# A change to a kernel

A Trainium2 kernel in Tile. Each change is traced through the code before it is run; then its result is given, and at the end why.

## The inputs

From the reference program:

~~~python
D_MODEL = 2048
BATCH = 1
SEQ = 512
DEPTH = 1
DEC_BATCH = 8
DEC_SEQ = 4
PAST_LEN = 2048
PAGE_SIZE = 128
POOL_WIDTH = D_MODEL // 2
POOL_WINDOWS = (2, 4, 8, 16)
POOL_GROUPS = len(POOL_WINDOWS)
POOL_GROUP_DIM = POOL_WIDTH // POOL_GROUPS
POOL_STATE = max(POOL_WINDOWS) - 1
N_HEADS = 16
HEAD_DIM = 64
N_KV_HEADS = 4
GQA = N_HEADS // N_KV_HEADS
ATT_WIDTH = N_HEADS * HEAD_DIM
KV_WIDTH = N_KV_HEADS * HEAD_DIM
N_KV_ROWS = 4
N_KV_PROJ = 6
BLOCK = 64
TOP_N = 16
WINDOW = 512
Q_BLOCK = 64
N_ATT_GATES = 3
SSM_WIDTH = D_MODEL // 2
SSM_GROUP_DIM = 16
SSM_GROUPS = SSM_WIDTH // SSM_GROUP_DIM
SSM_STATE = 64
DT_MIN = 0.001
DT_MAX = 0.1
N_BRANCH = 3
EPS = 1e-6
NEG = -1e30
FORCE = 1e4
IN_SPLITS = (POOL_WIDTH, POOL_WIDTH, ATT_WIDTH, N_KV_PROJ * KV_WIDTH, N_HEADS * N_ATT_GATES,
             ATT_WIDTH, SSM_WIDTH, SSM_WIDTH, N_BRANCH * D_MODEL)
D_IN = sum(IN_SPLITS)
IN_OFFSETS = tuple(int(v) for v in np.cumsum(IN_SPLITS)[:-1])
~~~

The reference program's inputs, by name, type and shape:

~~~text
x_prompt: float32 [1, 512, 2048]
x_sample: float32 [8, 4, 2048]
cache_kv: float32 [1, 160, 128, 4, 4, 64]
page_table: int32 [8, 16]
state_win_kv: float32 [1, 8, 512, 2, 4, 64]
state_pool: float32 [1, 8, 15, 1024]
state_ssm: float32 [1, 8, 2, 64, 64]
g_pre: float32 [1, 2048]
g_post: float32 [1, 2048]
w_in: float32 [1, 2048, 13872]
w_pool: float32 [1, 4, 256, 256]
pool_scale: float32 [1, 1024]
pe_cmp: float32 [1, 2, 64, 64]
w_phi: float32 [1, 2, 64, 64, 64]
lam_re: float32 [1, 64, 64]
lam_im: float32 [1, 64, 64]
log_step: float32 [1, 64]
b_re: float32 [1, 64, 64, 16]
b_im: float32 [1, 64, 64, 16]
c_re: float32 [1, 64, 16, 64]
c_im: float32 [1, 64, 16, 64]
d_skip: float32 [1, 1024]
w_glu: float32 [1, 1024, 1024]
w_br_pool: float32 [1, 1024, 2048]
w_br_nsa: float32 [1, 1024, 2048]
w_br_ssm: float32 [1, 1024, 2048]
w_out: float32 [1, 2048, 2048]
~~~

## The kernel

This version passes the check below. Parts that the changes do not touch are left out, as marked.

~~~python
from contextlib import ExitStack
import numpy as np
import concourse.bass as bass
import concourse.tile as tile
from concourse import bacc, mybir
from concourse._compat import with_exitstack
from concourse.bass_utils import run_bass_kernel_spmd
F32 = mybir.dt.float32
F32R = mybir.dt.float32r
I32 = mybir.dt.int32
AF = mybir.ActivationFunctionType
OP = mybir.AluOpType
# ... lines 13 to 16 left out
TP = 512
NB = 8
TS = 4
TOK = TP + NB * TS
HALF = TOK // 2
NEG = -1e30
EPS = 1e-6
NPAGE = 16
NPOOL = 160
def tiles(kind, *r):
    return [(kind, i) for i in range(*r)]
M_LIST = (tiles("su", 8) + tiles("pu", 8) + tiles("ag", 1) + tiles("kv", 12) + tiles("q", 8)
          + tiles("az", 8) + tiles("pz", 8) + tiles("sz", 8) + tiles("mg", 48))
def unit_list():
    units = []
    for n, (kind, i) in enumerate(M_LIST):
        units += [("in", n, 0), ("in", n, 1)]
        if kind == "pu" and i % 2:
            units.append(("pool", i // 2))
# ... lines 36 to 40 left out
UNITS = unit_list()
@with_exitstack
def kernel_body(ctx, tc, a):
    nc = tc.nc
    pe, dve, act, pool, sp = nc.tensor, nc.vector, nc.scalar, nc.gpsimd, nc.sync
    ctx.enter_context(tc.manual_schedule())
    def P(name, bufs=1, **kw):
        return tc.tile_pool(name=name, bufs=bufs, **kw)
    def R(name, bufs=1):
        return tc.tile_pool(name=name, bufs=bufs, side="right")
    dram = ctx.enter_context(P("dram", space=DR))
    consts = ctx.enter_context(P("consts"))
    wraw_p = ctx.enter_context(P("wraw", 3))
    wsp_p = ctx.enter_context(P("wsp", 4))
    ev_p = ctx.enter_context(P("ev", 2))
    psd = ctx.enter_context(P("psd", 3, space=PS))
    psb = ctx.enter_context(P("psb", 2, space=PS))
    def bank(tag, bufs):
        return psb.tile([128, 512], F32, name=tag, tag=tag, bufs=bufs)
    def drt(name, shape):
        return dram.tile(shape, F32, name=name)
    gates = drt("gates", [48, 128, TOK])
    zsil = {k: drt(k + "_sil", [8, 128, TOK]) for k in ("az", "pz", "sz")}
    ypool = drt("ypool", [8, 128, TOK])
    yatt = drt("yatt", [8, 128, TOK])
    yssm = drt("yssm", [8, 128, TOK])
# ... lines 67 to 72 left out
    qd = drt("qd", [8, 128, TOK])
    kdr = drt("kdr", [2, 2, 128, TOK])
# ... lines 75 to 77 left out
    x_p = xs.enter_context(P("x"))
    ident = consts.tile([128, 128], F32, name="ident")
    rstd = consts.tile([128, TOK], F32, name="rstd")
    gpre = consts.tile([128, 16], F32, name="gpre")
    gpost = consts.tile([128, 16], F32, name="gpost")
    pscale = consts.tile([128, 8], F32, name="pscale")
# ... lines 84 to 106 stand in the diff
        pe.matmul(ps, lhsT=l, rhs=xh, start=False, stop=False)
        pe.matmul(ps, lhsT=h, rhs=xl, start=False, stop=stop)
    deferred = []
    def later(fn):
# ... lines 111 to 184 stand in the diff
    KCP = kc_p.tile([128, 2, 17], F32, name="kcp")
    VNEW = kc_p.tile([32, 2, 2, 128], F32, name="vnew")
    QB = kc_p.tile([128, 2, 8, 4, 2, 4], F32, name="qbd")
    KN = kc_p.tile([128, 2, 2, 32], F32, name="kn")
    GQ = kc_p.tile([128, 4, 48], F32, name="gq")
    done = set()
    sub = {}
    def cols(hf):
        return slice(hf * HALF, (hf + 1) * HALF)
    def scaled(out, hf, ps):
        dve.tensor_tensor(out[:, cols(hf)], ps[:, :HALF], rstd[:, cols(hf)], op=OP.mult)
    def ev_tile(name, dt=F32, bufs=None):
        return ev_p.tile([128, TOK], dt, name=name, **({"bufs": bufs} if bufs else {}))
    def ev_kv(i, hf, ps, st):
        kind, p = divmod(i, 2)
        if hf == 0:
            st["t"] = ev_tile("e0")
        t = st["t"]
        scaled(t, hf, ps)
# ... lines 204 to 206 left out
        if kind in (2, 4):
            later(lambda: sp.dma_start(kdr[(kind - 2) // 2, p], t))
            done.add(("kv", i))
            return
        def tr():
            b = bank("o", 1)
# ... lines 213 to 215 left out
        def fin(b):
            v = ev_tile("e1")[:, :512]
            if kind < 2:
                act.activation(v.rearrange("q (h t k e) -> q t k h e", h=2, t=4, k=2),
                               b.rearrange("q (t k h e) -> q t k h e", t=4, k=2, h=2), AF.Copy)
            else:
                act.activation(v, b, AF.Copy)
            def st1():
                if kind >= 2:
                    sp.dma_start(vdr[(kind - 3) // 2, p].rearrange("q t c -> q (t c)"), v)
                    return
                for dh in range(2):
                    sp.dma_start(kvn[kind, dh, :, :, p * 64:(p + 1) * 64].rearrange("t q c -> q t c"),
                                 v[:, dh * 256:(dh + 1) * 256].rearrange("q (t c) -> q t c", t=4))
            later(st1)
            if kind >= 2:
                b2 = bank("o", 1)
                pe.transpose(b2[:32, :128], t[:, 512:544], ident)
                later(lambda: act.activation(VNEW[:, (kind - 3) // 2, p, :], b2[:32, :128], AF.Copy))
            done.add(("kv", i))
        later(tr)
    def ev_q(i, hf, ps, st):
        if hf == 0:
            st["t"] = ev_tile("e0")
        t = st["t"]
        scaled(t, hf, ps)
# ... lines 242 to 244 left out
    def ev_ag(i, hf, ps, st):
        if hf == 0:
            st["t"] = ev_tile("e0")
        t = st["t"]
        scaled(t, hf, ps)
# ... lines 250 to 252 left out
        act.activation(s[:48], t[:48], AF.Tanh, scale=0.5)
        dve.tensor_scalar(s[:48], s[:48], 0.5, 0.5, op0=OP.mult, op1=OP.add)
        def tr():
# ... lines 256 to 258 left out
            b = bank("o", 1)
            for qt in range(4):
                pe.transpose(b[:, qt * 48:(qt + 1) * 48], s[:48, qt * 128:(qt + 1) * 128], ident[:48, :48])
            later(lambda: act.activation(GQ, b[:, :192].rearrange("q (t c) -> q t c", t=4), AF.Copy))
            done.add("ag")
        later(tr)
    def ev_silu(kind, i, hf, ps, st):
        if hf == 0:
            st["t"] = ev_tile("e0")
        t = st["t"]
        scaled(t, hf, ps)
# ... lines 270 to 272 left out
        act.activation(s, t, AF.Tanh, scale=0.5)
        def fin():
            dve.scalar_tensor_tensor(t, s, 1.0, t, op0=OP.add, op1=OP.mult)
            later(lambda: sp.dma_start(zsil[kind][i], t))
        later(fin)
    def ev_mg(i, hf, ps, st):
        if hf == 0:
            st["t"] = ev_tile("e0")
        t = st["t"]
        scaled(t, hf, ps)
# ... lines 283 to 285 left out
        act.activation(s, t, AF.Tanh, scale=0.5)
        later(lambda: sp.dma_start(gates[i], s))
    def ev_su(i, hf, ps, st):
        if hf == 0:
            st["t"] = ev_tile("e0")
        t = st["t"]
        v = t[:, :512].rearrange("q (j m) -> q m j", j=8)
        n0 = HALF // 8
        if hf == 0:
            dve.tensor_tensor(v[:, :n0], ps[:, :HALF].rearrange("q (m j) -> q m j", j=8),
                              rstd[:, :HALF].rearrange("q (m j) -> q m j", j=8), op=OP.mult)
            return
        n1 = 64 - n0
        dve.tensor_tensor(v[:, n0:], ps[:, :n1 * 8].rearrange("q (m j) -> q m j", j=8),
                          rstd[:, HALF:512].rearrange("q (m j) -> q m j", j=8), op=OP.mult)
        dve.tensor_tensor(t[:, 512:].rearrange("q (t b) -> q b t", t=4),
                          ps[:, n1 * 8:HALF].rearrange("q (b t) -> q b t", b=8),
                          rstd[:, 512:].rearrange("q (b t) -> q b t", b=8), op=OP.mult)
        def fin():
# ... lines 305 to 308 left out
            done.add(("su", i))
        later(fin)
    PD = {}
    def ev_pu(i, hf, ps, st):
        pp = sub["pp"]
        w = (2, 4, 8, 16)[i // 2]
        if hf == 0:
            e = st["e"] = pp.tile([128, 527], F32, name="pe_p")
            es = st["es"] = pp.tile([128, 8, 19], F32, name="pe_s")
            sp.dma_start(es[:, :, 0:15], a["poolT"][i])
            dve.memset(e[:, :15], 0.0)
            dve.tensor_tensor(e[:, 15:15 + HALF], ps[:, :HALF], rstd[:, :HALF], op=OP.mult)
            return
        e, es = st["e"], st["es"]
        dve.tensor_tensor(e[:, 15 + HALF:], ps[:, :512 - HALF], rstd[:, HALF:512], op=OP.mult)
        dve.tensor_tensor(es[:, :, 15:], ps[:, 512 - HALF:HALF].rearrange("q (b t) -> q b t", b=8),
                          rstd[:, 512:].rearrange("q (b t) -> q b t", b=8), op=OP.mult)
# ... lines 326 to 333 left out
        bufs = [(sA, cA), (sB, cB)]
        n = 0
        while k < w:
# ... lines 337 to 344 left out
        dve.scalar_tensor_tensor(o[:, 15:], cur[:, 15:], 1.0 / w, e[:, 15:], op0=OP.mult, op1=OP.subtract)
        dve.scalar_tensor_tensor(co[:, :, 15:], cs[:, :, 15:], 1.0 / w, es[:, :, 15:],
                                 op0=OP.mult, op1=OP.subtract)
        h = pp.tile([128, TOK], F32R, name="pdh", bufs=2)
        l = pp.tile([128, TOK], F32R, name="pdl", bufs=2)
        act.activation(h[:, :512], o[:, 15:], AF.Copy)
        act.activation(h[:, 512:].rearrange("q (b t) -> q b t", b=8), co[:, :, 15:], AF.Copy)
        dve.tensor_tensor(l[:, :512], o[:, 15:], h[:, :512].bitcast(F32), op=OP.subtract)
        dve.tensor_tensor(l[:, 512:].rearrange("q (b t) -> q b t", b=8), co[:, :, 15:],
                          h[:, 512:].bitcast(F32).rearrange("q (b t) -> q b t", b=8), op=OP.subtract)
        PD[i] = (h, l)
    EV = {"kv": ev_kv, "q": ev_q, "ag": ev_ag, "su": ev_su, "pu": ev_pu, "mg": ev_mg,
          "az": lambda *v: ev_silu("az", *v), "pz": lambda *v: ev_silu("pz", *v),
# ... lines 358 to 386 stand in the diff
                h, l = (whi.pop(v), wlo.pop(v)) if half else (whi[v], wlo[v])
                for k in range(8):
                    kk = (v - u + half) * 8 + k
                    mm3(ps[:, :HALF], h[:, k], l[:, k], XH[kk][:, c], XL[kk][:, c], kk == 0, kk == 15)
        step(u, mms, lambda: EV[kind](i, half, ps, st))
    def pool_unit(u, gi):
        for md in range(2):
            ps2 = [psum(), psum()]
            def mms():
                h, l = whi[u], wlo[u]
                for hf in range(2):
                    for k in range(2):
                        xh, xl = PD[2 * gi + k]
                        mm3(ps2[hf][:, :HALF], h[:, 2 * md + k], l[:, 2 * md + k], xh[:, cols(hf)],
                            xl[:, cols(hf)], k == 0, k == 1)
            if md == 0:
                step(u, mms, None)
            else:
                mms()
            t = ev_tile("e0")
            for hf in range(2):
                dve.tensor_scalar(t[:, cols(hf)], ps2[hf][:, :HALF], pscale[:, 2 * gi + md:2 * gi + md + 1], None,
                                  op0=OP.mult)
            later(lambda t=t, i=2 * gi + md: sp.dma_start(ypool[i], t))
        whi.pop(u), wlo.pop(u)
    IDX = consts.tile([128, 128], I32, name="idx")
    PT = consts.tile([1, 128], I32, name="ptrow")
# ... lines 414 to 419 left out
            pool.indirect_dma_start(out=dst, out_offset=None, in_=a[table],
                                    in_offset=bass.IndirectOffsetOnAxis(ap=IDX[:, col:col + 1], axis=0))
    def make_idx():
        pi = consts.tile([128, 1], I32, name="pidx")
        pool.iota(pi, pattern=[[0, 1]], base=0, channel_multiplier=1)
        pf = consts.tile([128, 1], F32, name="pidxf")
# ... lines 426 to 432 stand in the diff
    def g_compress():
        with ExitStack() as s:
            cp = s.enter_context(R("cmp"))
            wphi = cp.tile([128, 2, 32, 64], F32, name="wphi")
            sp.dma_start(wphi, a["wphi"])
            ca_s = ExitStack()
            cap = ca_s.enter_context(R("ca", 2))
            jobs = [(b, k) for b in range(8) for k in range(2)]
            tiles = {}
            def fetch(n, pages):
                if n >= len(jobs):
                    return
                b, k = jobs[n]
                if n not in tiles:
# ... lines 447 to 455 stand in the diff
                for d0, d1, pgs in ((0, 16, (0, 8)), (16, 32, (8, 16))):
                    fetch(n + 1, range(*pgs))
                    for d in range(d0, d1):
                        for kv2 in range(2):
                            pe.matmul(acc_b[kv2 * 64:(kv2 + 1) * 64, :64], lhsT=wphi[:, k, d, :],
                                      rhs=t[:, :, kv2, d], start=(d == 0), stop=(d == 31))
                    yield
                act.activation(KC[:, k, b, :], acc_b[:, :64], AF.Copy)
# ... lines 464 to 466 left out
    def g_compress_prompt():
        while not all(("kv", i) in done for i in range(4)):
            yield
        yield
        with ExitStack() as s:
            cp = s.enter_context(R("cmpp"))
# ... lines 473 to 484 left out
            for k in range(2):
                b_ = bank("s", 2)
# ... lines 487 to 493 left out
                act.activation(KCP[:, k, :], b_[:, :17], AF.Copy)
                dve.tensor_scalar(KCP[:, k, :16], KCP[:, k, :16], KCP[:, k, 16:17], None, op0=OP.add)
                dve.tensor_scalar(KC[:, k], KC[:, k], KCP[:, k, 16:17], None, op0=OP.add)
    def g_ssm():
        while ("su", 7) not in done:
            yield
        s = ExitStack()
        sq = s.enter_context(R("ssm"))
        SH = sq.tile([128, 2, 32, 73], F32, name="sh")
        AR = sq.tile([128, 2, 32, 9], F32, name="apow")
        BB = sq.tile([128, 2, 32, 16], F32, name="bb")
        CC = sq.tile([128, 2, 32, 16], F32, name="cc")
        S2 = sq.tile([128, 2, 32, 8], F32, name="s2")
        X = [sq.tile([128, 8, 80], F32, name=f"x{i}") for i in range(2)]
# ... lines 508 to 514 left out
        pq = pr_s.enter_context(R("ssmp"))
# ... lines 516 to 589 left out
        dve.reciprocal(den, den)
# ... lines 591 to 597 left out
        tt(t1, t1, t2, op=OP.subtract)
# ... lines 599 to 601 left out
        def cmul(o_r, o_i, xr_, xi_, yr_, yi_, t):
            tt(o_r, xr_, yr_, op=OP.mult)
            tt(t, xi_, yi_, op=OP.mult)
            tt(o_r, o_r, t, op=OP.subtract)
# ... lines 606 to 615 left out
        A8 = sq.tile([128, 2, 2, 32], F32, name="a8")
# ... lines 617 to 622 left out
        def load_x(i):
            x = X[i % 2]
            gs = slice(8 * i, 8 * i + 8)
# ... lines 626 to 634 left out
        wp = wk_s.enter_context(R("ssmw", 2))
        load_x(0)
        W = {}
        def make_w(i):
            if i >= 8:
                return
            g = slice(4 * i, 4 * i + 4)
            w = wp.tile([128, 2, 4, 8, 16], F32, name="w")
            pr_, pi_ = AR[:, 0, g, 7::-1], AR[:, 1, g, 7::-1]
            for e, r_, x1, x2, op in ((dve, 0, 0, 1, OP.subtract), (pool, 1, 1, 0, OP.add)):
# ... lines 645 to 652 left out
        for n in range(10):
            i = n - 2
            if i >= 0:
                for r_ in range(2):
                    v = B2.pop((i, r_))[:, :288].rearrange("q (g c) -> q g c", g=4)
                    act.activation(SH[:, r_, 4 * i:4 * i + 4, 9:73], v[:, :, 0:64], AF.Copy)
                    act.activation(S2[:, r_, 4 * i:4 * i + 4, :], v[:, :, 64:72], AF.Copy)
            i = n - 1
            if 0 <= i < 8:
                x = X[i % 2]
                m1 = wp.tile([128, 2, 4, 128], F32, name="m1")
                for r_ in range(2):
                    act.activation(m1[:, r_].rearrange("q g n -> q (g n)"), B1.pop((i, r_)), AF.Copy)
                for r_ in range(2):
                    b = bank("s", 2)
# ... lines 668 to 673 left out
            if n < 8:
                w = W.pop(n)
                for r_ in range(2):
                    b = bank("t", 2)
# ... lines 678 to 680 left out
                    B1[n, r_] = b
                make_w(n + 1)
                if n < 7:
                    load_x(n + 1)
            yield
        wk_s.close()
# ... lines 687 to 694 stand in the diff
                t2_ = rp.tile([128, 2, 32], F32, name="t2")
                m(t1_, A8[:, 0], prev, op=OP.mult)
                m(t2_, A8[:, 1], prev[:, ::-1], op=OP.mult)
# ... lines 698 to 703 stand in the diff
        for r_ in range(2):
            a4r = AR[:, 0, :, 4:5].to_broadcast([128, 32, 8])
            a4i = AR[:, 1, :, 4:5].to_broadcast([128, 32, 8])
            m(t1_[:, r_], a4r, h0v[:, r_], op=OP.mult)
            m(t2_[:, r_], a4i, h0v[:, 1 - r_], op=OP.mult)
            m(t1_[:, r_], t1_[:, r_], t2_[:, r_], op=OP.subtract if r_ == 0 else OP.add)
# ... lines 710 to 718 left out
        yp = yk_s.enter_context(R("ssmy", 1))
# ... lines 720 to 727 left out
        def make_u(i):
            if i >= 8:
                return
            g = slice(4 * i, 4 * i + 4)
# ... lines 732 to 734 left out
            for e, r_, x1, x2, op in ((dve, 0, cr_, nci, OP.add), (pool, 1, nci, cr_, OP.subtract)):
# ... lines 736 to 740 left out
            for k in range(2):
                q = slice(64 * k, 64 * k + 64)
# ... lines 743 to 746 left out
        for n in range(11):
            i = n - 3
            if 0 <= i < 8:
                ys = yp.tile([128, 8, 72], F32, name="ys")
                for h in range(2):
                    act.activation(ys[:, h::2], YB.pop((i, h))[:, :288].rearrange("q (g n) -> q g n", g=4),
                                   AF.Copy)
                def st(i=i, ys=ys):
                    gs = slice(8 * i, 8 * i + 8)
                    sp.dma_start(y_p[:, :, gs, :].rearrange("l c g m -> (l c) g m"), ys[:, :, 8:72])
                    sp.dma_start(y_s[:, :, gs, :].rearrange("l c g b -> (l c) g b"), ys[0:64, :, 0:8])
                later(st)
            i = n - 2
            if 0 <= i < 8:
                x, u = X[i % 2], U.pop(i)
                for pr2 in range(2):
                    b = YB[i, pr2] = bank("s", 2)
# ... lines 764 to 768 left out
                for g2 in range(4):
                    for r_ in range(2):
                        for pr2 in range(2):
                            q = slice(pr2 * 64, pr2 * 64 + 64)
# ... lines 773 to 777 left out
            if 0 <= i < 8:
                load_x(i)
                ks = yp.tile([128, 128], F32, name="ks", bufs=2)
                act.activation(ks, KB.pop(i)[:, :128], AF.Copy)
# ... lines 782 to 789 left out
            if i < 8:
                u = U[i]
                b = KB[i] = bank("t", 2)
# ... lines 793 to 803 left out
    def g_prompt():
        while not all(("q", i) in done for i in range(8)):
            yield
        s = ExitStack()
        ap_ = s.enter_context(R("pat", 3))
        VN = ap_.tile([128, 4, 2, 2, 128], F32, name="vn", bufs=1)
        qs_s = ExitStack()
        qp = qs_s.enter_context(R("qt"))
# ... lines 812 to 814 left out
        def load_q():
            t = qp.tile([128, 512], F32, name="qt", bufs=4)
            sp.dma_start(t, qd[len(QT), :, :512])
            QT.append(t)
# ... lines 819 to 835 left out
        for k in range(2):
            q = slice(64 * k, 64 * k + 64)
# ... lines 838 to 843 left out
        b = bank("t", 2)
# ... lines 845 to 847 left out
        sc = bank("s", 2)
# ... lines 849 to 857 left out
        for pg in range(8):
            p, g = divmod(pg, 4)
            for k in range(2):
                q = slice(64 * k, 64 * k + 64)
# ... lines 862 to 872 left out
        dve.tensor_tensor(pc, pc, mx[:, :, :, None].to_broadcast([128, 4, 16, 8]), op=OP.subtract)
        act.activation(pc, pc, AF.Exp, scale=0.125)
        dve.tensor_reduce(sm, pc, axis=AX.X, op=OP.add)
        dve.reciprocal(sm, sm)
# ... lines 877 to 880 left out
        b = bank("t", 2)
# ... lines 882 to 885 left out
        act.activation(pct, b, AF.Copy)
# ... lines 887 to 890 left out
        hs = [slice(0, 64), slice(64, 128)]
# ... lines 892 to 896 left out
        def make_ks(p, br, k):
# ... lines 898 to 900 left out
            act.activation(h, t, AF.Copy)
            dve.tensor_tensor(l, t, h.bitcast(F32), op=OP.subtract)
            KS[br, k] = (h, l)
        def make_qs(pg):
            QS[pg] = []
            for k in range(2):
                t = dup(qd[pg, hs[k], :512])
                q = ap_.tile([128, 512], F32R, name=f"qs{k}", bufs=2)
                act.activation(q, t, AF.Copy)
                o = hs[1]
                dve.tensor_tensor(q[o], t[o], q[o].bitcast(F32), op=OP.subtract)
                QS[pg].append(q)
        make_qs(0)
        for n in range(4):
            make_ks(0, *divmod(n, 2))
        yield
        items = [(pg, it, n == 0, n == 4) for pg in range(8) for n, it in enumerate(L)]
        ob = {}
        st = {}
        def do_s(n):
            pg, it, _, _ = items[n]
            st[n] = [bank("s", 2) for k in range(2)]
            for br, qt, off in it:
                nk = (qt + 1) * 128
                for k in range(2):
                    for j in range(2):
                        pe.matmul(st[n][k][:, off:off + nk], lhsT=QS[pg][k][:, qt * 128:(qt + 1) * 128],
                                  rhs=KS[br, k][j][:, :nk], start=(j == 0), stop=(j == 1))
        def do_soft(n):
            pg, it, _, _ = items[n]
# ... lines 931 to 934 left out
            for k in range(2):
# ... lines 936 to 942 left out
                for j, (br, qt, off) in enumerate(it):
                    nk = (qt + 1) * 128
                    act.activation(pt[:, off:off + nk], b[:, off:off + nk], AF.Exp, scale=0.125,
                                   bias=m_[:, k, j:j + 1], accum_out=s_[:, k, j:j + 1])
# ... lines 947 to 974 left out
        def do_pv(n):
            pg, it, first, last = items[n]
# ... lines 977 to 995 left out
        at = lambda i: seq[i] if 0 <= i < len(seq) else None
# ... lines 997 to 1018 left out
    def g_decode():
# ... lines 1020 to 1089 left out
        act.activation(pc, pc, AF.Exp, scale=0.125)
# ... lines 1091 to 1114 left out
        act.activation(pct.rearrange("q r n -> q (r n)"), b[:32], AF.Copy)
# ... lines 1116 to 1122 left out
        O = bank("o", 1)
# ... lines 1124 to 1131 left out
        eb = bank("s", 2)
# ... lines 1133 to 1137 left out
        ss_ = s.enter_context(R("ds", 2))
        jobs = [(r, br) for r in range(4) for br in range(2)]
        S, ready, freed = {}, set(), [0]
        def s_gen():
            for n, (r, br) in enumerate(jobs):
                nch = 4 if br == 0 else 1
                nk = nch * 512
                while freed[0] < n - 3:
# ... lines 1146 to 1148 left out
                for c in range(nch):
                    b = bank("s", 2)
                    for b2 in range(2):
                        t = kt.pop((r, c if br == 0 else 4, b2))
# ... lines 1153 to 1158 left out
                    if c == 0:
                        bn = bank("t", 2)
# ... lines 1161 to 1172 left out
                    else:
                        act.activation(t_s[:, :512], b, AF.Copy)
# ... lines 1175 to 1179 left out
                def soft1(t_s=t_s, mx_=mx_, sm_=sm_):
                    dve.tensor_reduce(mx_, t_s, axis=AX.X, op=OP.max)
                    dve.tensor_scalar(mx_, mx_, -0.125, None, op0=OP.mult)
                    act.activation(t_s, t_s, AF.Exp, scale=0.125, bias=mx_, accum_out=sm_)
                def soft2(t_s=t_s, sm_=sm_, n=n, r=r, br=br):
                    dve.reciprocal(sm_, sm_)
# ... lines 1186 to 1189 left out
        def p_gen():
            prev, ptn = None, None
            for n, (r, br) in enumerate(jobs):
                nch = 4 if br == 0 else 1
                nk = nch * 512
                for c in range(nch):
                    while c == 0 and n not in ready and prev is None:
# ... lines 1197 to 1199 left out
                    while True:
                        go = n in ready
                        if go:
                            b = bank("t", 2)
# ... lines 1204 to 1206 left out
                            if c == 0:
                                bq = bank("s", 2)
# ... lines 1209 to 1211 left out
                        if prev is not None:
# ... lines 1213 to 1218 left out
                    act.activation(pt, b, AF.Copy)
                    if c == 0:
                        ptn = dp.tile([32, 128], F32, name="dptn")
                        act.activation(ptn, bq[:32, :128], AF.Copy)
                    prev = (n, c, pt, ptn if c == 0 else None)
            pv(*prev)
        def pv(n, c, pt, ptn):
            r, br = jobs[n]
            vs = [vt.pop((r, c if br == 0 else 4, b2)) for b2 in range(2)]
# ... lines 1228 to 1239 left out
        while gens:
# ... lines 1241 to 1247 left out
        act.activation(osb, O, AF.Copy)
        ot = bank("t", 2)
# ... lines 1250 to 1254 left out
        for k in range(2):
            q = slice(64 * k, 64 * k + 64)
# ... lines 1257 to 1265 left out
    yps = {}
    def open_y():
        yps["ld"] = ctx.enter_context(R("ld", 2))
        for n in "AB":
            yps[n] = ctx.enter_context(R("y" + n, 8))
    def split_y(br, y, scale):
        n = "B" if br in ("z", 2) else "A"
        h = yps[n].tile([128, TOK], F32R, name="yh" + n)
        l = yps[n].tile([128, TOK], F32R, name="yl" + n)
        act.activation(h, y, AF.Copy, scale=scale)
        YH[br].append(h)
        def fin():
            dve.scalar_tensor_tensor(l, y, scale, h.bitcast(F32), op0=OP.mult, op1=OP.subtract)
            YL[br].append(l)
        return fin
    def prep_y(br, src, sil):
        YH[br], YL[br] = [], []
        yz, fins = {}, []
        for k in range(10):
            if k < 8:
                y = yps["ld"].tile([128, TOK], F32, name="ly", bufs=3)
                z = yps["ld"].tile([128, TOK], F32, name="lz")
# ... lines 1288 to 1290 left out
            if fins:
                fins.pop()()
            if 0 < k < 9:
                y, z = yz.pop(k - 1)
                dve.tensor_tensor(y, y, z, op=OP.mult)
                fins.append(split_y(br, y, 0.5))
            yield
    def prep_z():
        YH["z"], YL["z"] = [], []
        yz, mid, fins = {}, [], []
        for k in range(11):
            if fins:
                fins.pop()()
            if mid:
                y, z = mid.pop()
                dve.scalar_tensor_tensor(y, z, 1.0, y, op0=OP.add, op1=OP.mult)
                fins.append(split_y("z", y, 0.5))
            if 0 < k < 9:
                y, z = yz.pop(k - 1)
                act.activation(z, y, AF.Square)
                dve.tensor_scalar(z, z, 0.044715, 1.0, op0=OP.mult, op1=OP.add)
                dve.tensor_tensor(z, z, y, op=OP.mult)
                act.activation(z, z, AF.Tanh, scale=0.7978845608028654)
                mid.append((y, z))
            if k < 8:
                y = yps["ld"].tile([128, TOK], F32, name="ly", bufs=3)
                z = yps["ld"].tile([128, TOK], F32, name="lz")
# ... lines 1318 to 1324 left out
    def g_copy():
        yield
        sp.dma_start(a["wko"], a["wkT"][:, :, :, 4:])
        yield
        sp.dma_start(a["wvo"], a["wvn"][:, 4:, :])
    def main_bg():
        yield from g_compress()
        yield from g_ssm()
        yield from g_compress_prompt()
        yield from g_prompt()
        yield from g_decode()
        att_s.close()
# ... lines 1337 to 1347 stand in the diff
                sub["pp"] = pool_side.enter_context(P("pp", 2))
                sub["icnt"] = sub["pp"].tile([128, 4, 15], F32, name="icnt", bufs=1)
                sp.dma_start(sub["icnt"], a["icnt"])
            if kind == "kv" and (i, un[2]) == (0, 0):
                pool_side.close()
            in_unit(u, un[1], un[2])
        elif un[0] == "pool":
            while pend_evac:
                pend_evac.pop(0)()
            pool_unit(u, un[1])
# ... lines 1358 to 1360 left out
    while bg:
        for g in bg[:]:
            try:
                next(g)
            except StopIteration:
                bg.remove(g)
    while pend_evac:
        pend_evac.pop(0)()
    for _ in range(3):
        old = deferred[:]
        deferred.clear()
        for fn in old:
            fn()
    xs.close()
    acc_p = ctx.enter_context(P("accp", 17))
    lg_p = ctx.enter_context(P("lgp", 3))
    xo_p = ctx.enter_context(P("xo", 12))
    gt = {}
    def load_gate(b, m):
# ... lines 1380 to 1385 stand in the diff
        load_gate(b, m)
        ps2 = [psum(), psum()]
        def mms():
            h, l = whi.pop(u), wlo.pop(u)
            for hf in range(2):
                c = slice(hf * HALF, (hf + 1) * HALF)
                for k in range(8):
                    mm3(ps2[hf][:, :HALF], h[:, k], l[:, k], YH[b][k][:, c], YL[b][k][:, c], k == 0, k == 7)
        def evac():
            g = gt.pop((b, m))
            if b == FIRST:
                o = acc_p.tile([128, TOK], F32, name="acc")
            else:
                o = g
            for hf in range(2):
                c = slice(hf * HALF, (hf + 1) * HALF)
                dve.scalar_tensor_tensor(o[:, c], g[:, c], 1.0, ps2[hf][:, :HALF], op0=OP.add, op1=OP.mult)
            if b == FIRST:
                ACC[m] = o
            elif b != LAST:
                pool.tensor_tensor(ACC[m], ACC[m], o, op=OP.add)
            else:
                dve.tensor_tensor(o, ACC.pop(m), o, op=OP.add)
                h = yps["B"].tile([128, TOK], F32R, name="mh", tag=("yhB", "ylB")[m // 8])
                l = acc_p.tile([128, TOK], F32R, name="ml", tag="acc")
                act.activation(h, o, AF.Copy, scale=0.5)
                dve.scalar_tensor_tensor(l, o, 0.5, h.bitcast(F32), op0=OP.mult, op1=OP.subtract)
                MH[m], ML[m] = h, l
        step(u, mms, evac)
    GA, GB = 256, 288
    def glu_unit(u, m):
        ps2 = [psum(), psum()]
        cols = (slice(0, GA), slice(GA, TOK))
        def mms():
            h, l = whi.pop(u), wlo.pop(u)
            for hf in range(2):
                n = cols[hf].stop - cols[hf].start
                for k in range(8):
                    mm3(ps2[hf][:, :n], h[:, k], l[:, k], YH["z"][k][:, cols[hf]], YL["z"][k][:, cols[hf]],
                        k == 0, k == 7)
        def evac():
            t = ev_tile("e0")
            z = ev_tile("e1")
            for hf in range(2):
                n = cols[hf].stop - cols[hf].start
                act.activation(t[:, cols[hf]], ps2[hf][:, :n], AF.Tanh, scale=0.5)
            dve.tensor_tensor(z, YH["z"][m].bitcast(F32), YL["z"][m].bitcast(F32), op=OP.add)
            dve.scalar_tensor_tensor(t, t, 1.0, z, op0=OP.add, op1=OP.mult)
            o = z
            dve.tensor_scalar(o[:, :512].rearrange("q (m l) -> q l m", l=8),
                              t[:, :512].rearrange("q (l m) -> q l m", l=8), 0.5, None, op0=OP.mult)
            dve.tensor_scalar(o[:, 512:].rearrange("q (b t) -> q t b", t=4),
                              t[:, 512:].rearrange("q (t b) -> q t b", t=4), 0.5, None, op0=OP.mult)
            later(lambda: sp.dma_start(yssm[m], o))
        step(u, mms, evac)
    OUT, XO = {}, []
    def load_xo():
# ... lines 1443 to 1475 stand in the diff
            if un[1:] == (0, 1):
                bg.append(prep_y(2, yssm, "sz"))
            if un[1:] == (2, 1):
                bg.append(prep_y(1, yatt, "az"))
            br_unit(u, un[1], un[2])
# ... lines 1481 to 1497 stand in the diff
    hd = []
    for p in range(2):
        for g in range(4):
            hd.append(np.concatenate([((2 * p + k) * 4 + g) * 64 + np.arange(64) for k in range(2)]))
    ssm = []
    for i in range(8):
        c, g = np.meshgrid(np.arange(2 * i, 2 * i + 2), np.arange(64), indexing="ij")
        ssm.append((g * 16 + c).reshape(-1))
    agc = []
    for j in range(3):
        for p in range(2):
            for g in range(4):
                for k in range(2):
                    agc.append(((2 * p + k) * 4 + g) * 3 + j)
    r = np.arange(128)
    return dict(hd=hd, ssm=ssm, cols={
# ... lines 1514 to 1517 left out
        "su": [su + s for s in ssm], "sz": [sz + s for s in ssm],
        "mg": [mg + 128 * i + r for i in range(48)]})
def shape_constants():
# ... lines 1521 to 1547 left out
    for g, w in enumerate((2, 4, 8, 16)):
# ... lines 1549 to 1551 left out
def blocks(w, rows, cols):
    return np.ascontiguousarray(w[np.ix_(rows, cols)])
def kernel(x_prompt, x_sample, cache_kv, page_table, state_win_kv, state_pool, state_ssm,
# ... lines 1555 to 1560 left out
    ins["xT"] = C(x.T).reshape(16, 128, TOK)
# ... lines 1562 to 1567 left out
    wd = np.empty((len(UNITS), 128, 8, 128), np.float32)
    def put(u, block):
        wd[u] = block.reshape(8, 128, 128).transpose(1, 0, 2)
    for u, un in enumerate(UNITS):
        if un[0] == "in":
            kind, i = M_LIST[un[1]]
            put(u, w_in[un[2] * 1024:(un[2] + 1) * 1024][:, cl["cols"][kind][i]])
        elif un[0] == "pool":
            g = wp[un[1]]
            put(u, np.concatenate([g[:, :128], g[:, 128:], np.zeros((512, 128), np.float32)], 0))
        elif un[0] == "br":
            put(u, brs[un[1]][:, un[2] * 128:(un[2] + 1) * 128])
        elif un[0] == "glu":
            put(u, glu[:, un[1] * 128:(un[1] + 1) * 128])
        else:
            put(u, w_out[un[2] * 1024:(un[2] + 1) * 1024, un[1] * 128:(un[1] + 1) * 128])
# ... lines 1584 to 1599 left out
    for n, v in (("gpre", g_pre), ("gpost", g_post)):
# ... lines 1601 to 1619 left out
    outs = dict(yT=(16, 128, TOK), kvT=(12, 128, TOK), wko=(8, 128, 2, 508), wvo=(8, 508, 256),
# ... lines 1621 to 1623 left out
    for n, v in ins.items():
        a[n] = nc.dram_tensor(n, v.shape, mybir.dt.from_np(v.dtype), kind="ExternalInput").ap()
    for n, s in outs.items():
        a[n] = nc.dram_tensor(n, s, F32, kind="ExternalOutput").ap()
# ... lines 1628 to 1630 left out
    y = np.asarray(r["yT"]).reshape(D, TOK).T
    yp, ys = C(y[:TP]).reshape(1, TP, D), C(y[TP:]).reshape(NB, TS, D)
    kv = np.asarray(r["kvT"]).reshape(1536, TOK).T
# ... lines 1634 to 1645 left out
~~~

## The check

Each version is built for the chip and then run in the instruction-level simulator with its race detector on. The run must end, and the outputs must be finite and agree with the reference within bounds. A version can fail by a data race, a semaphore race, a deadlock, NaN or inf, wrong values, a read of memory that it has not written, or a refusal by the build. The simulator fills memory that was never written with NaN and refuses most reads of bytes that still belong to an earlier tile. Tile gives a tile its slot at its first write; tiles of one tag take their slots in the order in which the code first writes them, while other ready work may be reordered; a deadlock over slots is found when the kernel is built. The race detector takes semaphore waits and drains, with what follows from them, as order. Queue order serves between TensorE's matmuls and transposes, except in the row-tile case below; on another engine it does not order a compute instruction's write after an earlier compute instruction's read, whatever the distance. It also counts as data races, when nothing orders them, two engines on one PSUM bank and 32-partition quadrant, reads included; two matmuls from different row tiles of one tiling mode into one bank and quadrant; and two Pool instructions in which different Q7 cores both read or both write the same 16 partitions, the cores being counted from each operand's start partition. A wait on an engine's compute instruction covers its earlier compute instructions. Most reads of SBUF or PSUM bytes last written under another tensor's name are refused, padding included.

## Change 1, to the kernel above

~~~diff
--- before.py
+++ after.py
@@ -84,23 +84,27 @@
     ones = consts.tile([128, 128], F32, name="ones")
     epsb = consts.tile([128, 1], F32, name="epsb")
     raw, whi, wlo = {}, {}, {}
+    lo_eng = [dve]
     nload = [0]
-    def w_load():
-        u = nload[0]
+    def w_load(u=None):
+        if u is None:
+            u = nload[0]
+            nload[0] += 1
         if u >= len(UNITS):
             return
-        nload[0] += 1
         t = wraw_p.tile([128, 8, 128], F32, name="wr")
         sp.dma_start(t, a["wd"][u])
         raw[u] = t
     def w_split(u):
         if u >= len(UNITS):
             return
+        if u in whi:
+            return
         hi = wsp_p.tile([128, 8, 128], F32R, name="whi")
         lo = wsp_p.tile([128, 8, 128], F32R, name="wlo")
         r = raw.pop(u)
         act.activation(hi, r, AF.Copy)
-        dve.tensor_tensor(lo, r, hi.bitcast(F32), op=OP.subtract)
+        lo_eng[0].tensor_tensor(lo, r, hi.bitcast(F32), op=OP.subtract)
         whi[u], wlo[u] = hi, lo
     def mm3(ps, h, l, xh, xl, start, stop):
         pe.matmul(ps, lhsT=h, rhs=xh, start=start, stop=False)
@@ -111,74 +115,93 @@
         deferred.append(fn)
     bg = []
     state = {"u": 0}
-    def step(u, mms, evac):
+    def run_deferred():
         old = deferred[:]
         deferred.clear()
         for fn in old:
             fn()
+    def step(u, mms, evac):
+        run_deferred()
         for g in bg[:]:
             try:
                 next(g)
             except StopIteration:
                 bg.remove(g)
-        while pend_evac and u > 1:
+        while pend_evac and u > 5:
             pend_evac.pop(0)()
+            if u == 6:
+                run_deferred()
         w_split(u + 2)
         w_load()
         mms()
         if evac is not None:
             pend_evac.append(evac)
     pend_evac = []
-    w_load()
     xr_s = ExitStack()
-    xr_p = xr_s.enter_context(P("xr", 3))
-    XH, XL = [], []
+    xr_p = xr_s.enter_context(P("xr"))
+    XH, XL, XR = [], [], []
+    w_load(0)
     sp.dma_start(gpre, a["gpre"])
+    for k in range(0, 16, 2):
+        t = xr_p.tile([128, 2, TOK], F32, name=f"xr{k}")
+        sp.dma_start(t, a["xT"][k:k + 2].rearrange("k q t -> q k t"))
+        XR += [t[:, 0], t[:, 1]]
+        if k in (0, 6):
+            w_load({0: 2, 6: 1}[k])
     dve.memset(ones, 1.0 / D)
     dve.memset(epsb, EPS)
-    accs = [xr_p.tile([128, TOK], F32, name=f"sqacc{i}", bufs=1) for i in range(2)]
-    for k in range(16):
-        t = xr_p.tile([128, TOK], F32, name="xr")
-        sp.dma_start(t, a["xT"][k])
-        if k in (3, 8):
-            w_load()
+    def x_split(k):
         h = x_p.tile([128, TOK], F32R, name=f"xh{k}")
         l = x_p.tile([128, TOK], F32R, name=f"xl{k}")
-        act.activation(h, t, AF.Copy, scale=gpre[:, k:k + 1])
-        dve.scalar_tensor_tensor(l, t, gpre[:, k:k + 1], h.bitcast(F32), op0=OP.mult, op1=OP.subtract)
-        if k < 2:
-            act.activation(accs[k], t, AF.Square)
-        else:
-            s = xr_p.tile([128, TOK], F32, name="sq", bufs=2)
-            act.activation(s, t, AF.Square)
-            (pool if k % 2 else dve).tensor_tensor(accs[k % 2], accs[k % 2], s, op=OP.add)
+        act.activation(h, XR[k], AF.Copy, scale=gpre[:, k:k + 1])
+        dve.scalar_tensor_tensor(l, XR[k], gpre[:, k:k + 1], h.bitcast(F32), op0=OP.mult, op1=OP.subtract)
         XH.append(h)
         XL.append(l)
-        if k in (1, 9):
-            w_split(k // 8)
-    w_load()
+    w_split(0)
+    for k in range(16):
+        x_split(k)
+        if k == 0:
+            w_split(2)
+            w_load(3)
+            w_load(4)
+        if k == 8:
+            w_split(1)
+            w_load(5)
+        if k == 10:
+            w_split(3)
+            w_load(6)
+    nload[0] = 7
     for nm, t in (("ident", ident), ("gpost", gpost), ("pscale", pscale)):
         sp.dma_start(t, a[nm])
-    def rms_finish(acc_ts, tmp_pool):
-        v = tmp_pool.tile([128, TOK], F32, name="rv", bufs=1)
-        s = tmp_pool.tile([128, TOK], F32, name="rs", bufs=1)
+    def rms_half(hf, acc_ts, tmp_pool):
+        v = tmp_pool.tile([128, HALF], F32, name="rv", bufs=1)
+        s = tmp_pool.tile([128, HALF], F32, name="rs", bufs=1)
+        p = bank("s", 2)
+        c = slice(hf * HALF, (hf + 1) * HALF)
+        for n, t in enumerate(acc_ts):
+            pe.matmul(p[:, :HALF], lhsT=ones, rhs=t, start=(n == 0), stop=(n == len(acc_ts) - 1))
+        act.activation(s, p[:, :HALF], AF.Sqrt, bias=epsb)
+        dve.tensor_scalar(v, p[:, :HALF], EPS, None, op0=OP.add)
+        r = rstd[:, c]
+        dve.reciprocal(r, s)
+        dve.tensor_tensor(s, r, r, op=OP.mult)
+        dve.tensor_tensor(s, s, v, op=OP.mult)
+        dve.tensor_scalar(s, s, -0.5, 1.5, op0=OP.mult, op1=OP.add)
+        dve.tensor_tensor(r, r, s, op=OP.mult)
+    def first_squares():
+        accs = [xr_p.tile([128, TOK], F32, name=f"sqacc{i}") for i in range(2)]
+        for k in range(16):
+            if k < 2:
+                act.activation(accs[k], XR[k], AF.Square)
+            else:
+                s = xr_p.tile([128, TOK], F32, name="sq", bufs=3)
+                act.activation(s, XR[k], AF.Square)
+                (pool if k % 2 else dve).tensor_tensor(accs[k % 2], accs[k % 2], s, op=OP.add)
+        return accs
+    def first_stats(accs):
         for hf in range(2):
-            p = bank("s", 2)
-            c = slice(hf * HALF, (hf + 1) * HALF)
-            for n, t in enumerate(acc_ts):
-                pe.matmul(p[:, :HALF], lhsT=ones, rhs=t[:, c], start=(n == 0), stop=(n == len(acc_ts) - 1))
-            act.activation(s[:, c], p[:, :HALF], AF.Sqrt, bias=epsb)
-            dve.tensor_scalar(v[:, c], p[:, :HALF], EPS, None, op0=OP.add)
-            r = rstd[:, c]
-            dve.reciprocal(r, s[:, c])
-            dve.tensor_tensor(s[:, c], r, r, op=OP.mult)
-            dve.tensor_tensor(s[:, c], s[:, c], v[:, c], op=OP.mult)
-            dve.tensor_scalar(s[:, c], s[:, c], -0.5, 1.5, op0=OP.mult, op1=OP.add)
-            dve.tensor_tensor(r, r, s[:, c], op=OP.mult)
-    def first_stats():
-        rms_finish(accs, xr_p)
+            rms_half(hf, [t[:, hf * HALF:(hf + 1) * HALF] for t in accs], xr_p)
         xr_s.close()
-    pend_evac.append(first_stats)
     att_s = ExitStack()
     kc_p = att_s.enter_context(P("kc", side="right"))
     KC = kc_p.tile([128, 2, 8, 64], F32, name="kc")
@@ -358,29 +381,31 @@
           "sz": lambda *v: ev_silu("sz", *v)}
     def psum():
         return psd.tile([128, 512], F32, name="d")
+    def first_tiles():
+        ps = [[psum(), psum()], [psum(), bank("t", 2)]]
+        for half in range(2):
+            w = [(whi.pop(v), wlo.pop(v)) for v in (half, 2 + half)]
+            for k in range(8):
+                kk = half * 8 + k
+                for n in range(2):
+                    for hf in range(2):
+                        mm3(ps[n][hf][:, :HALF], w[n][0][:, k], w[n][1][:, k], XH[kk][:, cols(hf)],
+                            XL[kk][:, cols(hf)], kk == 0, kk == 15)
+            w_split(4 + half)
+            w_load()
+            if half == 0:
+                accs = first_squares()
+        for n in range(2):
+            st = {}
+            for hf in range(2):
+                pend_evac.append(lambda n=n, hf=hf, st=st: EV["su"](M_LIST[n][1], hf, ps[n][hf], st))
+        return accs
     def in_unit(u, n, half):
         kind, i = M_LIST[n]
-        if n == 0:
-            if half == 0:
-                in_unit.ps = [psum(), psum()]
-            ps2 = in_unit.ps
-            def mms():
-                h, l = whi.pop(u), wlo.pop(u)
-                for k in range(8):
-                    for hf in range(2):
-                        kk = half * 8 + k
-                        mm3(ps2[hf][:, :HALF], h[:, k], l[:, k], XH[kk][:, cols(hf)], XL[kk][:, cols(hf)],
-                            kk == 0, kk == 15)
-            def evac():
-                st = {}
-                for hf in range(2):
-                    EV[kind](i, hf, ps2[hf], st)
-            step(u, mms, evac if half else None)
-            return
         if half == 0:
             in_unit.st = {}
         st = in_unit.st
-        ps = psum()
+        ps = psum() if n != 2 else bank("to"[half], 2 - half)
         c = cols(half)
         def mms():
             for v in (u - half, u - half + 1):
@@ -426,7 +451,7 @@
         dve.tensor_copy(pf, pi)
         sp.dma_start(PT, a["pt"])
         sp.dma_start(IDX, a["pt"].to_broadcast([128, 128]))
-        f = xr_p.tile([128, 128], F32, name="idxf", bufs=1)
+        f = consts.tile([128, 128], F32, name="idxf", bufs=1)
         dve.tensor_copy(f, IDX)
         dve.tensor_scalar(f, f, 128.0, pf, op0=OP.mult, op1=OP.add)
         dve.tensor_copy(IDX, f)
@@ -447,9 +472,11 @@
                     tiles[n] = cap.tile([128, 16, 256], F32, name="ca")
                 for pg in pages:
                     gather(tiles[n][:, pg, :], f"c{k}", b * 16 + pg)
-            fetch(0, range(16))
-            for _ in range(5):
-                yield
+            fetch(0, range(8))
+            yield
+            fetch(0, range(8, 16))
+            yield
+            yield
             for n, (b, k) in enumerate(jobs):
                 t = tiles[n].rearrange("q g (m k e) -> q (g m) k e", m=4, k=2)
                 acc_b = bank("s", 2)
@@ -687,8 +714,9 @@
         rk_s = ExitStack()
         rp = rk_s.enter_context(R("ssmr", 2))
         m = dve.tensor_tensor
-        for c0 in range(0, 64, 8):
-            for c in range(c0, c0 + 8):
+        lo_eng[0] = pool
+        for c0 in range(0, 64, 6):
+            for c in range(c0, min(64, c0 + 6)):
                 prev = SH[:, :, :, 8 + c]
                 nxt = SH[:, :, :, 9 + c]
                 t1_ = rp.tile([128, 2, 32], F32, name="t1")
@@ -698,6 +726,7 @@
                 m(t1_, t1_, t2_, op=OP.add)
                 m(nxt, nxt, t1_, op=OP.add)
             yield
+        lo_eng[0] = dve
         t1_ = rp.tile([128, 2, 32, 8], F32, name="h41", bufs=1)
         t2_ = rp.tile([128, 2, 32, 8], F32, name="h42", bufs=1)
         h0v = SH[:, :, :, 0:8]
@@ -1337,11 +1366,17 @@
         open_y()
         yield from prep_y(0, ypool, "pz")
         yield from prep_z()
-    bg.append(main_bg())
-    bg.append(g_copy())
+    accs = first_tiles()
     u = 0
     pool_side = ExitStack()
     for u, un in enumerate(UNITS):
+        if u < 4:
+            continue
+        if u == 5:
+            first_stats(accs)
+        if u == 6:
+            bg.append(main_bg())
+            bg.append(g_copy())
         if un[0] == "in":
             kind, i = M_LIST[un[1]]
             if kind == "pu" and i == 0 and un[2] == 0:
@@ -1380,6 +1415,7 @@
         t = lg_p.tile([128, TOK], F32, name="lg")
         sp.dma_start(t, gates[b * 16 + m])
         gt[b, m] = t
+    OUT_U = len(UNITS) - 32
     ACC, MH, ML = {}, {}, {}
     FIRST, LAST = 0, 1
     def br_unit(u, b, m):
@@ -1443,33 +1479,47 @@
         if len(XO) < 16:
             XO.append(xo_p.tile([128, TOK], F32, name="xo"))
             sp.dma_start(XO[-1], a["xT"][len(XO) - 1])
+    ps_acc = {}
     def out_unit(u, m, half):
-        if half == 0:
-            out_unit.ps = [psum(), psum()]
-        ps2 = out_unit.ps
+        ps = psum()
+        c = cols(half)
+        v0 = OUT_U + 2 * m
         def mms():
-            h, l = whi.pop(u), wlo.pop(u)
-            for hf in range(2):
-                c = slice(hf * HALF, (hf + 1) * HALF)
+            for v in (v0, v0 + 1):
+                h, l = (whi.pop(v), wlo.pop(v)) if half else (whi[v], wlo[v])
                 for k in range(8):
-                    kk = half * 8 + k
-                    mm3(ps2[hf][:, :HALF], h[:, k], l[:, k], MH[kk][:, c], ML[kk][:, c], kk == 0, kk == 15)
+                    kk = (v - v0) * 8 + k
+                    mm3(ps[:, :HALF], h[:, k], l[:, k], MH[kk][:, c], ML[kk][:, c], kk == 0, kk == 15)
         def evac():
-            o = yps["A"].tile([128, TOK], F32, name="yo", tag=("yhA", "ylA")[m // 8])
-            OUT[m] = o
-            sq_ = yps["ld"].tile([128, TOK], F32, name="lz")
-            for hf in range(2):
-                c = slice(hf * HALF, (hf + 1) * HALF)
-                dve.tensor_copy(o[:, c], ps2[hf][:, :HALF])
-                act.activation(sq_[:, c], ps2[hf][:, :HALF], AF.Square)
+            if half == 0:
+                OUT[m] = yps["A"].tile([128, TOK], F32, name="yo", tag=("yhA", "ylA")[m // 8])
+            act.activation(OUT[m][:, c], ps[:, :HALF], AF.Copy, scale=gpost[:, m:m + 1])
+            sq_ = yps["ld"].tile([128, HALF], F32, name="lz")
+            act.activation(sq_, ps[:, :HALF], AF.Square)
             if m == 0:
-                OUT["acc"] = yps["ld"].tile([128, TOK], F32, name="ly", bufs=3)
-                pool.tensor_copy(OUT["acc"], sq_)
+                ps_acc[half] = yps["ld"].tile([128, HALF], F32, name="ly", bufs=3)
+                dve.tensor_copy(ps_acc[half], sq_)
+            elif m < 15:
+                dve.tensor_tensor(ps_acc[half], ps_acc[half], sq_, op=OP.add)
             else:
-                pool.tensor_tensor(OUT["acc"], OUT["acc"], sq_, op=OP.add)
-            if m < 12:
+                ps_acc["last"] = sq_
+            if half and m < 12:
                 load_xo()
-        step(u, mms, evac if half else None)
+        step(u, mms, evac)
+    def finish(half):
+        while pend_evac:
+            pend_evac.pop(0)()
+        rms_half(half, [ps_acc[half], ps_acc["last"]], ev_p)
+    def normalize(half):
+        c = cols(half)
+        for m in range(16):
+            t = OUT[m][:, c]
+            e = pool if m % 3 == 2 else dve
+            e.tensor_tensor(t, t, rstd[:, c], op=OP.mult)
+            e.tensor_tensor(t, t, XO[m][:, c], op=OP.add)
+            (sp if m % 2 else act).dma_start(a["yT"][m, :, c], t)
+            if half == 0:
+                load_xo()
     for u in range(first_tail, len(UNITS)):
         un = UNITS[u]
         if un[0] == "br":
@@ -1481,17 +1531,15 @@
         elif un[0] == "glu":
             glu_unit(u, un[1])
         else:
-            out_unit(u, un[1], un[2])
-    while pend_evac:
-        pend_evac.pop(0)()
-    rms_finish([OUT["acc"]], ev_p)
-    for m in range(16):
-        t = OUT[m]
-        dve.scalar_tensor_tensor(t, t, gpost[:, m:m + 1], rstd, op0=OP.mult, op1=OP.mult)
-        e = pool if m % 3 == 2 else dve
-        e.tensor_tensor(t, t, XO[m], op=OP.add)
-        (sp if m % 2 else act).dma_start(a["yT"][m], t)
-        load_xo()
+            if un[1] == 14 and un[2] == 0:
+                w_split(u + 3)
+            m, half = un[1:] if un[1] < 14 else ((14, 0), (15, 0), (14, 1), (15, 1))[u - len(UNITS) + 4]
+            out_unit(u, m, half)
+            if (m, half) == (14, 1):
+                finish(0)
+    normalize(0)
+    finish(1)
+    normalize(1)
 def col_lists():
     off = np.cumsum([0, 1024, 1024, 1024, 1536, 48, 1024, 1024, 1024, 6144])
     pu, pz, q, kv, ag, az, su, sz, mg = off[:9]
~~~

### Trace

1. Hunks in order.
- Weights: `w_load(u=None)` takes an explicit unit, `w_split` skips units already in `whi`, and `lo` goes through `lo_eng[0]` (tags `wr` 3, `whi`/`wlo` 4).
- `step`: `run_deferred` is split out, and evacuations are held until u > 5.
- Startup: x is loaded as eight [128,2,TOK] tiles, all resident, and splitting is separated in `x_split`.
- `rms_half` replaces `rms_finish`, with [128,HALF] `rv`/`rs`. `first_squares` is added, and `first_stats` is rewritten to take `accs`.
- `first_tiles` runs units 0-3 on three `d` banks and one `t` bank. Tile n=2 uses `t` and `o`.
- `idxf` moves to `consts`, and the compress fetch is staggered.
- The SSM recurrence goes in chunks of 6, with `lo_eng[0] = pool`.
- The main loop starts at u=4, stats come at u=5, and bg is appended at u=6.
- The output is by halves: `out_unit`, `finish`, `normalize`, tags `lz`, `ly`, `yhA`/`ylA`, and the `xo` pool.

2. Do the raw and split weights fit their slots? Loads go 0, 2, 1 into three `wr` slots. `w_split(0)` and `w_split(2)` free two, and 3, 4 follow. Split 1 frees one for 5, split 3 frees one for 6, and `nload[0] = 7`. Splits 0, 2, 1, 3 fill four `whi` slots. The half 0 matmuls pop 0 and 2, then `w_split(4)` takes unit 0's slot and unit 7 is loaded. The half 1 matmuls pop 1 and 3, then split 5 and load 8. At u=4, `w_split(6)` and load 9 follow, so step u loads u+5. Live splits there are 4, 5, 6. The counts hold.

3. Do the banks of the first six evacuations stay distinct? `first_tiles` takes `d` 1, 2, 3 and `t` 1. At u=4 `bank("to"[0], 2)` is the second `t`, and at u=5 `bank("o", 1)` is the one `o`. `first_stats` uses `s` twice. That is 3+2+2+1 = 8 banks. At u=6 `psum()` is called before `step`, but it is first written in `mms()`, after the loop `while pend_evac and u > 5` has emitted the evacuations that free its bank. No PE wait precedes its releaser.

4. Does `e0` with two slots survive three su tiles at u=6? The evacuations are (0,0), (0,1), (1,0), (1,1), (2,0), (2,1). `if u == 6: run_deferred()` issues su 0's `fin` after the second and su 1's after the fourth, both before su 2 writes `e0`. `fin`'s body is partly left out. The lambdas bind `n`, `hf` and `st`, and half 0 creates `st["t"]` before half 1 reads it.

5. `rstd` is written by `first_stats` at u=5 and first read at u=6. `xr_s.close()` comes in the same call; `f` in `make_idx` now lives in `consts`. The caller of `make_idx` is left out. XR space: 16·2176 + 2·2176 + 3·2176 + 2·1088 = 47872 bytes. With x at 69632, `wsp` 32768, `wr` 12288 and roughly 20 KiB of the rest, the sum lies well under 208 KiB.

6. Is GpSimd legal for `lo`? Its operands `r`, `hi` and `lo` are all SBUF, full 128 partitions from 0, so each Q7 core keeps its own 16 partitions. Matmuls depend on `lo` through Tile's tracking, whichever engine writes it. In the recurrence, chunks 0, 6, ..., 60 with `min(64, c0 + 6)` cover c = 0..63 once.

7. Weights in the reordered tail, N = len(UNITS): at u=N-4, `w_split(u + 3)` splits N-1. Step N-5 had loaded up to N, so `raw` holds N-2 and N-1. Live splits N-4, N-3, N-1, then N-2, are four, and those of tile 13 were popped at N-5. At u=N-3 the split of N-1 returns early. (15,0) reads N-2 and N-1 without popping, (14,1) pops N-4 and N-3, and (15,1) pops the last two.

8. Sums of squares: (0,0) and (0,1) create two `ly` tiles of three slots. `ps_acc["last"]` from (15,0) is one `lz`, and (14,1) takes the other. `finish(0)` reads "last" before (15,1) makes a third. `OUT[m]` is written by ACT from PSUM with `scale=gpost[:, m:m + 1]`, the form already used for `h`. `normalize` then multiplies by `rstd` and adds x, the same value as before. Each half is complete before its statistics.

9. How many `xo` slots do the halves need? `xo_p = ctx.enter_context(P("xo", 12))` is unchanged, and `load_xo` makes up to 16 tiles of one tag. `if half and m < 12: load_xo()` issues XO[0] to XO[11], filling all 12 slots. In the old tail each XO[m] was read once, over all columns, before `load_xo()` issued its successor, so XO[12] could take XO[0]'s slot. Now `normalize(0)` reads `XO[m][:, c]` for columns 0-271 only, and `normalize(1)` reads columns 272-543 of the same tile.

10. Running `normalize(0)`: m=0 multiplies and adds XO[0] half 0 on DVE and stores, then `load_xo()` emits the DMA into XO[12]. Its slot must come from a released tile. XO[0]'s last access is `normalize(1)` m=0, and all twelve live tiles are likewise read again there, so none is free. m=1, 2, 3 add the loads of XO[13..15], each equally without a slot. At m=12, 12 % 3 = 0, so `e` is DVE, and its `e.tensor_tensor(t, t, XO[12][:, c], ...)` needs that load.

11. Does another line release a slot earlier? `finish(1)` and `normalize(1)` are emitted only after all of `normalize(0)`. `xo` has no second tag, no larger `bufs`, and no reload of XO[0] under a new name. So XO[12]'s DMA waits for DVE's add on XO[0] in `normalize(1)`. That add sits behind DVE's add on XO[12] in `normalize(0)`, which waits for the DMA. The SP queue also stops at that DMA with later stores behind it.

12. Could reordering open the cycle? By data alone `normalize(1)` m=0 does not need XO[12], so a free scheduler might move it up. The body, however, runs under `tc.manual_schedule()`, and its hand-made order of `later` queues and generators shows that the written order is meant to be kept. In that order each engine queue runs in sequence and the cycle is closed. The Trainium skill does not say what that mode allows, which is the remaining doubt.

13. Weighing: weights, banks, staging tiles and arithmetic close on their own lines. The one fault is twelve `xo` slots for sixteen tiles that each stay live across both halves. It does not depend on timing, and it is met when slots are assigned at build. The forecast is a deadlock over slots of `xo`, at the load of XO[12].

Verdict before the run: it deadlocks (chance of passing: 10 in 100).

### Result

The version deadlocked.

~~~text
DeadlockException: Deadlock detected!
Tile xo_28545 (needed by I-28546, InstDMACopy from kernel.py::1481) is waiting for a slot of tag 'xo' (without tag= or offset=, a tile's tag is its name) of pool 'xo' (bufs=12); all of that tag's slots are held by xo_26745, xo_26866, xo_26987, xo_27108, xo_27229, xo_27350, xo_27471, xo_27592, xo_27713, xo_27834, xo_27955, xo_28076.
If the tiles on a line above must be live at the same time, raise bufs= for their tag or give some of them another tag.
  line 1676, in kernel: with tile.TileContext(nc) as tc:
~~~

## Trying a fix

Steps 9 to 11 found this fault. `xo_28545`, loaded at line 1481, is XO[12]; the twelve holders named are XO[0] to XO[11], against `bufs=12`. A repair must let half 0 release its share; half-width tiles do so within the same space.

~~~diff
--- before.py
+++ after.py
@@ -1410,5 +1410,5 @@
     acc_p = ctx.enter_context(P("accp", 17))
     lg_p = ctx.enter_context(P("lgp", 3))
-    xo_p = ctx.enter_context(P("xo", 12))
+    xo_p = ctx.enter_context(P("xo", 24))
     gt = {}
     def load_gate(b, m):
@@ -1477,7 +1477,8 @@
     OUT, XO = {}, []
     def load_xo():
-        if len(XO) < 16:
-            XO.append(xo_p.tile([128, TOK], F32, name="xo"))
-            sp.dma_start(XO[-1], a["xT"][len(XO) - 1])
+        if len(XO) < 32:
+            half, m = divmod(len(XO), 16)
+            XO.append(xo_p.tile([128, HALF], F32, name="xo"))
+            sp.dma_start(XO[-1], a["xT"][m, :, cols(half)])
     ps_acc = {}
     def out_unit(u, m, half):
@@ -1504,5 +1505,5 @@
             else:
                 ps_acc["last"] = sq_
-            if half and m < 12:
+            if m < 12:
                 load_xo()
         step(u, mms, evac)
@@ -1517,5 +1518,5 @@
             e = pool if m % 3 == 2 else dve
             e.tensor_tensor(t, t, rstd[:, c], op=OP.mult)
-            e.tensor_tensor(t, t, XO[m][:, c], op=OP.add)
+            e.tensor_tensor(t, t, XO[16 * half + m], op=OP.add)
             (sp if m % 2 else act).dma_start(a["yT"][m, :, c], t)
             if half == 0:
~~~

Twenty-four loads fill 24 slots of 1088 bytes, the same 26112 bytes as before. In `normalize(0)`, loads 24 to 31 follow the adds on tiles 0 to 7, whose slots they take, so no load waits on `normalize(1)`. Sixteen full-width slots would need 8704 more bytes in a nearly full tail. The slice and index cover each half once. The risk left is a race or wrong values elsewhere in the change, which the deadlock hid. Chance of passing: 85 in 100.

The patched version passed the check.

The passing run confirms that the split tiles break the cycle and that the check finds no second fault behind it; the patched version was not run on a chip. The patch cures the fault, adds no ordering and keeps the sweeps by halves. It gives up one full-width load of x per tile: 32 half-width loads replace 16. The word "must" above is too strong: sixteen full-width slots would also break the cycle if they fit. No run tried sixteen full-width slots.

## Why change 1 failed

Two rules decide the case, together with the written order of steps 11 and 12, which keeps `normalize(1)` behind `normalize(0)`. A tag has `bufs` slots, as the message shows; and a tile keeps its slot until its last reader, which comes from Tile, whose release of a tile depends on all of its accessors. Before the change, one add over all columns was each XO[m]'s last reader and stood just before the next `load_xo()`, so the load found a slot that was being released.

On a chip. The build stops while the instructions are being ordered, so no program exists and nothing reaches a chip.

The trace in hindsight. The forecast was right. Steps 9 and 10 decided it, and step 11 adds the ordering through DVE and SP that closes the cycle.

Step 7 has one slip: "Step N-5 had loaded up to N" cannot be literal, because there is no unit N and `w_load` returns there. Step N-6 loaded N-1, and `raw` holds N-2 and N-1 as the step says.

The result settles the doubt in step 12 about whether `normalize(1)` might be moved up: it was not. Step 12's reading of `tc.manual_schedule()` was a guess. Step 4 rested partly on the left-out body of `fin`, and step 5 on an estimated rest and the unseen caller of `make_idx`. The patched version passed with those parts unchanged, which agrees with step 13's view that the slots of `xo` were the one fault for the check.

To carry over. When a pass over tiles from a rotating pool is split into two sweeps, recompute each tile's last reader, and check that `bufs` covers the newly loaded tile together with every tile still live when a later load of that tag is issued inside the first sweep.
